# A change to a kernel

A Trainium2 kernel in Tile. Each change is traced through the code before it is run; then its result is given, and at the end why.

## The inputs

From the reference program:

~~~python
D_MODEL = 1024
BATCH = 1
SEQ = 512
DEPTH = 2
GRID_W = 64
CTX_LEN = 256
N_BRANCH = 4
BRANCH_W = 512
RW_HEADS = 8
RW_HEAD = 64
RW_C = RW_HEADS * RW_HEAD
RW_DECAY_LORA = 64
RW_ICLR_LORA = 64
RW_GN_EPS = 64e-5
RW_SHIFT_W = 3 * RW_C + RW_DECAY_LORA + RW_ICLR_LORA
CONV_CH = 512
CONV_K = 31
CONV_LN_EPS = 1e-5
WA_HEADS = 8
WA_KV_HEADS = 2
WA_HEAD = 64
WA_GROUP = WA_HEADS // WA_KV_HEADS
WINDOW = 128
BLOCK = 128
WA_SCALE = WA_HEAD ** -0.5
MLA_HEADS = 8
MLA_Q_RANK = 256
MLA_KV_RANK = 128
MLA_NOPE = 64
MLA_ROPE = 32
MLA_V = 64
MLA_SCALE = (MLA_NOPE + MLA_ROPE) ** -0.5
ROPE_BASE = 10000.0
NORM_EPS = 1e-6
IN_SPLITS = (
    ("rw", RW_SHIFT_W),
    ("cv_glu", 2 * CONV_CH),
    ("wa_q", WA_HEADS * WA_HEAD),
    ("wa_k", WA_KV_HEADS * WA_HEAD),
    ("wa_v", WA_KV_HEADS * WA_HEAD),
    ("mla_dq", MLA_Q_RANK),
    ("mla_dkv", MLA_KV_RANK),
    ("mla_kr", MLA_ROPE),
    ("z", N_BRANCH * BRANCH_W),
    ("gate", N_BRANCH * D_MODEL),
)
~~~

The reference program's inputs, by name, type and shape:

~~~text
x: float32 [1, 512, 1024]
c: float32 [1, 1024]
ctx: float32 [1, 256, 1024]
c_ctx: float32 [1024]
norm_w: float32 [2, 1024]
ada_w: float32 [2, 1024, 3072]
ada_b: float32 [2, 3072]
w_in: float32 [2, 1024, 10016]
rwkv_mu: float32 [2, 1664]
rwkv_w0: float32 [2, 2, 512]
rwkv_w_up: float32 [2, 2, 64, 512]
rwkv_a0: float32 [2, 2, 512]
rwkv_a_up: float32 [2, 2, 64, 512]
rwkv_k_k: float32 [2, 512]
rwkv_k_a: float32 [2, 512]
rwkv_r_k: float32 [2, 8, 64]
rwkv_gn_w: float32 [2, 512]
rwkv_gn_b: float32 [2, 512]
conv_w: float32 [2, 31, 512]
conv_b: float32 [2, 512]
conv_ln_w: float32 [2, 512]
conv_ln_b: float32 [2, 512]
attn_sink: float32 [2, 8]
mla_q_norm: float32 [2, 256]
mla_q_up: float32 [2, 256, 768]
mla_kv_norm: float32 [2, 128]
mla_kv_up: float32 [2, 128, 1024]
w_branch: float32 [2, 4, 512, 1024]
w_out: float32 [2, 1024, 1024]
final_norm_w: float32 [1024]
~~~

## The kernel

This version passes the check below. Parts that the changes do not touch are left out, as marked.

~~~python
import math
from contextlib import ExitStack
import numpy as np
import concourse.bass as bass
import concourse.tile as tile
from concourse import mybir
F32 = mybir.dt.float32
F32R = mybir.dt.float32r
BF16 = mybir.dt.bfloat16
AF = mybir.ActivationFunctionType
ALU = mybir.AluOpType
AX = mybir.AxisListType
PSUM = bass.MemoryType.PSUM
DRAM = bass.MemoryType.DRAM
D = 1024
KT = 8
TC, TX = 256, 512
TT_ = TC + TX
NL = 2
SEG_C, SEG_X = (0, TC), (TC, TT_)
C0 = math.exp(-0.5)
NCH = TT_ // 64
NCC = TC // 64
GT, GC, NG = 256, 4, 3
TILES = {}
def _tile_columns():
    cols = []
    def add(name, lst):
        TILES[name] = len(cols)
        cols.append(list(lst) + [-1] * (128 - len(lst)))
# ... lines 31 to 62 left out
def branch_rows(b, i):
    if b == 2:
        return list(range(64 * i, 64 * i + 64)) + list(range(64 * (4 + i), 64 * (4 + i) + 64))
    return list(range(128 * i, 128 * i + 128))
COLS = _tile_columns()
NT = len(COLS)
PAR = {}
def _par_layout():
    off = 0
    for name, n in (("nw", 8), ("adab", 24), ("mu", 13), ("w0", 8), ("a0", 8), ("kk", 4), ("ka", 4),
                    ("rk", 4), ("gnw", 4), ("gnb", 4), ("cb", 4), ("clw", 4), ("clb", 4), ("qn", 2),
                    ("kvn", 1), ("sink", 8), ("cw", 124), ("fnw", 8)):
        PAR[name] = (off, n)
        off += n
    return off
NPAR = _par_layout()
CST = {}
def _constants():
# ... lines 81 to 83 left out
    def add(name, a):
        nonlocal off
        CST[name] = (off, a.shape[1])
        parts.append(a.astype(f))
        off += a.shape[1]
# ... lines 89 to 92 left out
    add("mask", np.tile(np.concatenate([strict, incl], 1), (2, 1)))
    add("blk", np.kron(np.eye(2), np.ones((64, 64))))
    add("ones", np.ones((128, 128)))
    add("eye2", np.tile(np.eye(64), (2, 1)))
    add("scan", np.tile((np.arange(GT) % 64 != 0).astype(f)[None], (128, 1)))
    add("sel", (np.arange(128)[:, None] % 32 == np.arange(2)[None, :]).astype(f))
    return np.concatenate(parts, 1)
CONST = _constants()
NCONST = CONST.shape[1]
def _rope_tables():
# ... lines 103 to 105 left out
    def tab(q4):
        freqs = (np.float32(10000.0) ** (-np.arange(q4, dtype=f) / f(q4))).astype(f)
        cos, sin = np.zeros((4 * q4, TX), f), np.zeros((4 * q4, TX), f)
        for h in range(2):
            ang = pos[h][None, :] * freqs[:, None]
            for m in range(2):
                rows = slice(2 * q4 * h + q4 * m, 2 * q4 * h + q4 * (m + 1))
                cos[rows] = np.cos(ang)
                sin[rows] = np.sin(ang) * (-1 if m == 0 else 1)
        return cos, sin
# ... lines 116 to 125 left out
    return np.concatenate([np.tile(c, (2, 1)), np.tile(s, (2, 1)), m, rot, lo, hi], 1).astype(f)
ROPE = _rope_tables()
def pack(inp):
    f = np.float32
    A = {k: np.asarray(v) for k, v in inp.items()}
# ... lines 131 to 151 left out
    def put(name, a):
        o, n = PAR[name]
        par[:, :, o:o + n] = a.reshape(NL, n, 128).transpose(0, 2, 1)
# ... lines 155 to 169 left out
class Net:
    def __init__(self, es, tc, a, out, taps=None):
        self.es, self.tc, self.nc, self.a, self.out = es, tc, tc.nc, a, out
        self.taps = taps or {}
        self.uid = 0
        nc = self.nc
        self.cp = es.enter_context(tc.tile_pool(name="const", bufs=1))
        self.hp = es.enter_context(tc.tile_pool(name="hx", bufs=KT))
        self.wp = es.enter_context(tc.tile_pool(name="w", bufs=2))
        self.ps = es.enter_context(tc.tile_pool(name="ps", bufs=1, space=PSUM))
        self.dr = es.enter_context(tc.tile_pool(name="dr", bufs=1, space=DRAM))
        self.cst = self.cp.tile([128, NCONST], F32, name="cst")
        nc.sync.dma_start(self.cst, a["cst"])
    def n(self, s):
        self.uid += 1
        return f"{s}_{self.uid}"
    def c(self, name):
        o, n = CST[name]
        return self.cst[:, o:o + n]
    def pm(self, name, i=0, n=1):
        o, _ = PAR[name]
        return self.par[:, o + i:o + i + n]
    def pd(self, n=512):
        return self.ps.tile([128, n], F32, tag="d", name=self.n("d"), bufs=2)
    def psum(self, tag, shape, bufs):
        return self.pp.tile(shape, F32, tag=tag, name=self.n(tag), bufs=bufs)
    def pA(self, shape):
        return self.psum("A", shape, 3)
    def pB(self, shape):
        return self.psum("B", shape, 2)
    def pE(self, shape):
        return self.psum("E", shape, 1)
    def pS(self):
        return self.psum("S", [128, 1024], 2)
    def pT(self, shape):
        return self.psum("T", shape, 1)
    def tap(self, name, ap):
        if name in self.taps:
            self.nc.sync.dma_start(self.taps[name], ap)
    def split_w(self, src, n=1024):
        nc, tc = self.nc, self.tc
        out = []
        for o in range(0, n, 512):
            raw = self.wp.tile([128, 512], F32, tag="raw", name=self.n("raw"), bufs=3)
            hi = self.wp.tile([128, 512], F32R, tag="wh", name=self.n("wh"), bufs=3)
            lo = self.wp.tile([128, 512], F32R, tag="wl", name=self.n("wl"), bufs=3)
            with tc.high_priority(1000000):
                nc.sync.dma_start(raw, src[:, o:o + 512])
                nc.scalar.copy(hi, raw)
                nc.gpsimd.tensor_tensor(out=lo, in0=raw, in1=hi.bitcast(F32), op=ALU.subtract)
            out.append((hi, lo))
        return out
    def mm3(self, ps, wh, wl, xh, xl, first, last):
        mm = self.nc.tensor.matmul
        mm(ps, lhsT=wh, rhs=xh, start=first, stop=False)
        mm(ps, lhsT=wh, rhs=xl, start=False, stop=False)
        mm(ps, lhsT=wl, rhs=xh, start=False, stop=last)
    def dense(self, w, xs, segs):
        outs = []
        nk = len(xs)
        for s0, s1 in segs:
            ps = self.pd(s1 - s0)
            outs.append(ps)
            for h, (wh, wl) in enumerate(w):
                for i in range(4):
                    k, c = 4 * h + i, slice(128 * i, 128 * i + 128)
                    self.mm3(ps, wh[:, c], wl[:, c], xs[k][0][:, s0:s1], xs[k][1][:, s0:s1], k == 0, k == nk - 1)
        return outs
    def proj(self, l, name, segs):
        return self.dense(self.split_w(self.a["w_in"][l, TILES[name]]), self.hx, segs)
    def silu_c(self, xp):
        nc, cp = self.nc, self.cp
        cT = xp.tile([128, 16], F32, name="cT")
        nc.sync.dma_start(cT, self.a["cT"])
        th = xp.tile([128, 16], F32, name="cth")
        nc.scalar.activation(th, cT, AF.Tanh, scale=0.5)
        nc.vector.tensor_scalar(out=th, in0=th, scalar1=0.5, scalar2=0.5, op0=ALU.mult, op1=ALU.add)
        self.sc = cp.tile([128, KT, 32], F32, name="silc")
        nc.vector.memset(self.sc, 0.0)
        nc.vector.tensor_tensor(out=self.sc[:, :, 0:2], in0=cT.rearrange("p (k j) -> p k j", j=2),
                                in1=th.rearrange("p (k j) -> p k j", j=2), op=ALU.mult)
    def ada(self, pool, bufs, psum, l, fts, mod, par):
        nc = self.nc
        for ft in fts:
            bank = psum([128, 130])
            ps, pm = bank[:, :128], bank[:, 128:]
            for h in range(2):
                raw = pool.tile([128, 512], F32, tag="araw", name=self.n("ada"), bufs=bufs)
# ... lines 258 to 261 left out
            s = pool.tile([128, 128], F32, tag="adas", name=self.n("adas"), bufs=min(bufs, 2))
# ... lines 263 to 267 left out
    def ada_later(self, n=1):
        for _ in range(min(n, len(self.later))):
            self.ada(self.gp, 1, self.pT, *self.later.pop(0))
    def layer_params(self, l):
        nc, cp = self.nc, self.cp
        par = cp.tile([128, NPAR], F32, tag="par", name=f"par{l}", bufs=2)
        nc.sync.dma_start(par, self.a["par"][l])
        mod = cp.tile([128, 24, 2], F32, tag="mod", name=f"mod{l}", bufs=2)
        return par, mod
    def derived(self):
        nc = self.nc
        d = self.cp.tile([128, 64], F32, tag="dpar", name=self.n("dpar"), bufs=1)
        self.dp = {}
        off = 0
        for name, src, m, b in (("mu1", "mu", -1.0, 1.0), ("muh", "mu", 0.5, 0.0), ("w0h", "w0", 0.5, 0.0),
                                ("a0h", "a0", 0.5, 0.0), ("ka1", "ka", -0.5, 1.0), ("kah", "ka", 0.5, 0.0)):
            n = PAR[src][1]
            nc.vector.tensor_scalar(out=d[:, off:off + n], in0=self.pm(src, 0, n), scalar1=m, scalar2=b,
                                    op0=ALU.mult, op1=ALU.add)
            self.dp[name] = d[:, off:off + n]
            off += n
    def rstd(self, pool, sqs, scale, eps, segs, nm):
        nc = self.nc
        out = pool.tile([128, TT_], F32, tag="rstd", name=self.n(nm), bufs=1)
        for s0, s1 in segs:
            ps = self.pB([128, s1 - s0])
            for i, sq in enumerate(sqs):
                nc.tensor.matmul(ps, lhsT=self.c("ones"), rhs=sq[:, s0:s1], start=i == 0, stop=i == len(sqs) - 1)
            nc.vector.tensor_scalar(out=out[:, s0:s1], in0=ps, scalar1=scale, scalar2=eps, op0=ALU.mult, op1=ALU.add)
            nc.scalar.activation(out[:, s0:s1], out[:, s0:s1], AF.Sqrt)
            nc.vector.reciprocal(out[:, s0:s1], out[:, s0:s1])
        return out
    def norm_mod(self, l, xt):
        nc, tc = self.nc, self.tc
        with tc.tile_pool(name=f"nm{l}", bufs=2, reuse_waits="tile") as pool:
            A = self.cp.tile([128, KT, 2], F32, tag="modA", name=self.n("modA"), bufs=1)
            sqs = []
            for k in range(KT):
                sq = pool.tile([128, TT_], F32, tag="sq", name=self.n("sq"), bufs=2)
# ... lines 307 to 310 left out
            for k in range(KT):
                nc.vector.scalar_tensor_tensor(out=A[:, k], in0=self.mod[:, 8 + k, :], scalar=1.0,
                                               in1=self.pm("nw", k, 1).to_broadcast([128, 2]), op0=ALU.add, op1=ALU.mult)
                hi = self.hp.tile([128, TT_], F32R, tag="hxh", name=self.n("hxh"))
                lo = self.hp.tile([128, TT_], F32R, tag="hxl", name=self.n("hxl"))
                t = pool.tile([128, TT_], F32, tag="hxt", name=self.n("hxt"), bufs=3)
# ... lines 317 to 324 left out
    def shift_mix(self, rp, pss, segs, m, o):
        nc = self.nc
        for ps, (s0, s1) in zip(pss, segs):
            n = s1 - s0
            f = rp.tile([128, TX + 2], F32, tag="f", name=self.n("f"), bufs=1)
            nc.gpsimd.memset(f[:, 0:n + 2:n + 1], 0.0)
            nc.scalar.copy(f[:, 1:1 + n], ps)
            nc.gpsimd.tensor_tensor(out=o[:, s0:s1], in0=f[:, 0:n], in1=f[:, 2:2 + n], op=ALU.add)
            nc.scalar.activation(f[:, 1:1 + n], f[:, 1:1 + n], AF.Identity, scale=self.dp["mu1"][:, m:m + 1])
            nc.vector.scalar_tensor_tensor(out=o[:, s0:s1], in0=o[:, s0:s1], scalar=self.dp["muh"][:, m:m + 1],
                                           in1=f[:, 1:1 + n], op0=ALU.mult, op1=ALU.add)
    def rwkv(self, l, rp):
        nc = self.nc
        self.last = l == NL - 1
        both = (SEG_C, SEG_X)
        wa = rp.tile([128, TT_], F32, tag="wa", name=self.n("wa"), bufs=1)
# ... lines 341 to 344 left out
        def fill(n):
            for _ in range(min(n, len(units))):
                units.pop(0)()
        self.rwkv_proj(l, rp, 0)
        st = self.rwkv_state(l, rp, 0)
# ... lines 350 to 376 left out
    def rwkv_proj(self, l, rp, p):
        nc = self.nc
        both = (SEG_C, SEG_X)
        for i, nm in ((1, "k"), (2, "v"), (0, "r")):
            segs = (SEG_X,) if self.last and nm == "r" else both
            t = rp.tile([128, TT_], F32, tag="stg", name=self.n("stg"), bufs=1)
            self.shift_mix(rp, self.proj(l, f"{nm}{p}", segs), segs, 4 * i + p, t)
            d = self.dr.tile([128, TT_], F32, tag=f"{nm}mix", name=self.n(f"{nm}mix"), bufs=4)
            self.rkv[nm, p] = d
            nc.sync.dma_start(d[:, segs[0][0]:TT_], t[:, segs[0][0]:TT_])
    def rwkv_state(self, l, rp, p):
        nc = self.nc
        st = {"p": p, "KB": {}, "KR": {}, "v2": {}, "M": None, "o": {}, "c": None}
        st["wup"] = rp.tile([128, 2, 128], F32, tag="wup", name=self.n("wup"), bufs=1)
        nc.sync.dma_start(st["wup"], self.a["w_up"][l].rearrange("p (d c) -> p d c", d=2)[:, :, 128 * p:128 * p + 128])
        st["Dl"] = rp.tile([128, 2, NCH], F32, tag="Dl", name=self.n("Dl"), bufs=2)
        st["bon"] = self.dr.tile([128, TT_], F32, tag="bon", name=self.n("bon"), bufs=2)
        return st
    def rwkv_prep(self, rp, g, wa, st):
        nc = self.nc
        p = st["p"]
        s0, s1 = GT * g, GT * g + GT
        n = GT
        readout = not (self.last and g == 0)
        for x in ((0,) if g == 0 else (1, 2) if g == 1 else ()):
            st["KB"][x] = rp.tile([128, 2, GC, 2, 64], F32, tag="KB", name=self.n("KB"), bufs=4)
            st["KR"][x] = rp.tile([128, GC, 2, 2, 64], F32, tag="KR", name=self.n("KR"), bufs=4)
            st["v2"][x] = rp.tile([128, GC, 2, 64], F32, tag="v2", name=self.n("v2"), bufs=4)
        dest = (g, (0, 2, 1)[g])
        ch = lambda ap: ap.rearrange("p (c t) -> p c t", t=64)
        T = lambda nm, tag="tmp", bufs=4: rp.tile([128, GT], F32, tag=tag, name=self.n(nm), bufs=bufs)
        V, S, P = nc.vector, nc.scalar, nc.gpsimd
        col = lambda nm, i: self.pm(nm, i)
        dcol = lambda nm, i: self.dp[nm][:, i:i + 1]
        Dl = st["Dl"]
# ... lines 412 to 416 left out
        P.tensor_copy(st["v2"][dest[0]][:, :, 1, :], ch(v))
        S.copy(st["v2"][dest[1]][:, :, 0, :], ch(v)[:, ::-1, ::-1])
        sq = T("sq")
        S.activation(sq, k, AF.Square, scale=col("kk", p))
        ps = self.pE([128, n])
        nc.tensor.matmul(ps, lhsT=self.c("blk"), rhs=sq, start=True, stop=True)
        inv = T("inv")
        V.tensor_scalar(out=inv, in0=ps, scalar1=1e-24, scalar2=None, op0=ALU.max)
# ... lines 425 to 427 left out
        V.scalar_tensor_tensor(out=kk, in0=k, scalar=col("kk", p), in1=inv, op0=ALU.mult, op1=ALU.mult)
        kx, ky = T("kx"), T("ky")
        V.tensor_scalar(out=kx, in0=k, scalar1=dcol("kah", p), scalar2=None, op0=ALU.mult)
        V.tensor_scalar(out=ky, in0=k, scalar1=dcol("ka1", p), scalar2=None, op0=ALU.mult)
        kds = []
        for d in range(2):
# ... lines 434 to 452 left out
            L = T("L")
            V.tensor_tensor_scan(out=L, data0=self.c("scan"), data1=lw, initial=0.0, op0=ALU.mult, op1=ALU.add)
            E = rp.tile([128, GC, 65], F32, tag="E", name=self.n("E"), bufs=1)
# ... lines 456 to 475 left out
    def rwkv_gram(self, rp, st):
# ... lines 477 to 479 left out
        for c in range(0, NCH, 2):
            x, cl = c // GC, c % GC
            KB, KR = st["KB"][x], st["KR"][x]
            w = 64 if (self.last and x == 0) else 128
            G = rp.tile([128, 2, 2, 2, 128], F32, tag="G", name=self.n("G"), bufs=NCH // 2 + 1)
# ... lines 485 to 498 left out
    def rwkv_inverse(self, rp, st):
        nc = self.nc
        V, S, P = nc.vector, nc.scalar, nc.gpsimd
        Gs = st["G"]
        nb = 2 * NCH
        T = lambda nm, tag: rp.tile([128, 32, 32], F32, tag=tag, name=self.n(nm), bufs=1)
        AT, B, X = T("AT", "AT"), T("B", "B"), T("X", "X")
        P.memset(AT[:, :, nb:32], 0.0)
        for x, G in enumerate(Gs):
# ... lines 508 to 513 left out
        V.transpose(out=flat(B), in_=flat(AT))
        P.memset(X, 0.0)
        P.memset(flat(X)[:, ::33], 1.0)
        tmp = rp.tile([128, 256], F32, tag="Xt", name=self.n("Xt"), bufs=1)
# ... lines 518 to 523 left out
        U, TA = T("U", "AT"), T("TA", "B")
        V.transpose(out=TA.rearrange("p q s -> p s q"), in_=X)
        V.transpose(out=U.rearrange("p q t -> p t q"), in_=X.rearrange("p s t -> p t s"))
        Y = T("Y", "X")
        TM = rp.tile([128, nb, 64], F32, tag="TM", name=self.n("TM"), bufs=1)
# ... lines 529 to 535 left out
        for q0, q1 in ((0, 16), (16, 24)):
            ps = self.pA([128, q1 - q0, 32])
            for q in range(q0, q1):
                for d in range(2):
                    a, b = slice(64 * d, 64 * d + 32), slice(64 * d + 32, 64 * d + 64)
                    nc.tensor.matmul(ps[b, q - q0, :], lhsT=Gq[q // 4][a, q % 4, d, 32:64], rhs=TA[a, q, :],
                                     start=True, stop=True)
            for d in range(2):
                b = slice(64 * d + 32, 64 * d + 64)
                S.copy(Y[b, q0:q1, :], ps[b])
            ps = self.pA([128, q1 - q0, 32])
            for q in range(q0, q1):
                for d in range(2):
                    a, b = slice(64 * d, 64 * d + 32), slice(64 * d + 32, 64 * d + 64)
                    nc.tensor.matmul(ps[a, q - q0, :], lhsT=Y[b, q, :], rhs=TM[b, q, 32:64], start=True, stop=True)
            for d in range(2):
                a = slice(64 * d, 64 * d + 32)
                S.mul(TM[a, q0:q1, 32:64], ps[a], -1.0)
    def rwkv_chunk(self, rp, st, c):
        cur = st["c"] or self.chunk_front(rp, st, c)
        st["c"] = self.chunk_front(rp, st, c + 2) if c + 2 < NCH else None
        self.chunk_back(rp, st, c, *cur)
    def chunk_front(self, rp, st, c):
        nc = self.nc
        V, S, mm = nc.vector, nc.scalar, nc.tensor.matmul
        half = (slice(0, 64), slice(64, 128))
        ident = self.c("ident")
        g, cl = c // GC, c % GC
        KB, KR, v2, G, TM = st["KB"][g], st["KR"][g], st["v2"][g], st["G"][c // 2], st["TM"]
        T = lambda nm, shape, bufs=2: rp.tile(shape, F32, tag=nm, name=self.n(nm), bufs=bufs)
        psa = self.pA([128, 2, 2, 128])
        psb = self.pA([128, 2, 2, 128])
        for i in range(2):
            for d in range(2):
                nc.tensor.transpose(psa[:, i, d], KB[:, d, cl + i].rearrange("p a b -> p (a b)"), ident)
        for i in range(2):
            nc.tensor.transpose(psb[:, 0, i], KR[:, cl + i, 0].rearrange("p a b -> p (a b)"), ident)
            nc.tensor.transpose(psb[:, 1, i], v2[:, cl + i].rearrange("p a b -> p (a b)"), ident)
        KBt = T("KBt", [128, 2, 2, 2, 64])
        X = T("Xc", [128, 2, 2, 128], 1)
        VU = T("VU", [128, 2, 2, 2, 64])
        S.copy(KBt.rearrange("p i d j n -> p (i d j n)"), psa.rearrange("p i d n -> p (i d n)"))
        S.copy(X[:, :, :, 0:64], psb[:, 0].rearrange("p i (j n) -> p i j n", j=2))
        for d in range(2):
            h = half[1 - d]
            V.tensor_copy(VU[h, d], psb[h, 1].rearrange("p i (j v) -> p i j v", j=2))
        ps = self.pA([128, 2, 2, 64])
        for i in range(2):
            for j in range(2):
                for d in range(2):
                    h = half[1 - d]
                    mm(ps[half[d], i, j], lhsT=G[h, j, i, d, 0:64], rhs=VU[h, d, i, j], start=True, stop=True)
        S.mul(X[:, :, :, 64:128], ps, -1.0)
        ps = self.pA([128, 2, 2, 128])
        for i in range(2):
            for j in range(2):
                for d in range(2):
                    h = half[d]
                    mm(ps[h, i, j], lhsT=TM[h, 2 * c + 2 * j + i, :], rhs=X[h, i, j, :], start=True, stop=True)
        W = T("W", [128, 2, 2, 64], 1)
        V.tensor_copy(W, ps[:, :, :, 0:64])
        for d in range(2):
            h = half[d]
            S.copy(VU[h, d], ps[h, :, :, 64:128])
        return KBt, VU, W
    def chunk_back(self, rp, st, c, KBt, VU, W):
        nc, tc = self.nc, self.tc
        V, S, mm = nc.vector, nc.scalar, nc.tensor.matmul
        half = (slice(0, 64), slice(64, 128))
        g, cl = c // GC, c % GC
        KR, G, Dl = st["KR"][g], st["G"][c // 2], st["Dl"]
        T = lambda nm, shape, bufs=2: rp.tile(shape, F32, tag=nm, name=self.n(nm), bufs=bufs)
        read = not (self.last and g == 0)
        PT = T("PT", [128, 2, 2, 64])
        RT = T("RT", [128, 2, 2, 64])
        pps = [self.pB([128, 2, 2, 64]) for d in range(2)]
        for x in range(2 if read else 1):
            for i in range(2):
                for j in range(2):
                    for d in range(2):
                        h = half[d]
                        mm(pps[d][half[j], x, i], lhsT=W[h, i, j],
                           rhs=G[h, j, i, d, 64:128] if x else KBt[h, i, d, j], start=True, stop=True)
        for d, pp in enumerate(pps):
            V.tensor_tensor(out=PT[:, d], in0=self.c("eye2").unsqueeze(1).to_broadcast([128, 2, 64]), in1=pp[:, 0],
                            op=ALU.subtract)
            if read:
                V.tensor_tensor(out=RT[:, d], in0=KR[:, cl:cl + 2, 1, d, :], in1=pp[:, 1], op=ALU.subtract)
        ps = self.pB([128, 2, 2, 64])
        for i in range(2):
            for d in range(2):
                for j in range(2):
                    mm(ps[half[j], d, i], lhsT=KBt[:, i, d, j], rhs=VU[:, d, i, j], start=True, stop=True)
        Q = T("Q", [128, 2, 2, 64])
        V.tensor_tensor(out=Q, in0=ps, in1=Dl[:, :, c:c + 2].unsqueeze(3).to_broadcast([128, 2, 2, 64]), op=ALU.mult)
        Ms = []
        for i in range(2):
            M = st["M"]
            Ms.append(M)
            if c + i == NCH - 1:
                break
            if M is None:
                st["M"] = Q[:, :, 0]
                continue
            pm = self.pB([128, 2, 64])
            for d in range(2):
                for j in range(2):
                    mm(pm[half[j], d], lhsT=PT[half[j], d, i], rhs=M[half[j], d], start=True, stop=True)
            M2 = T("M", [128, 2, 64], 2)
            for d in range(2):
                V.scalar_tensor_tensor(out=M2[:, d], in0=pm[:, d], scalar=Dl[:, d, c + i:c + i + 1], in1=Q[:, d, i],
                                       op0=ALU.mult, op1=ALU.add)
            st["M"] = M2
        if not read:
            return
        po = self.pB([128, 2, 2, 64])
        with tc.manual_schedule(engines={mybir.EngineType.PE}):
            for i in range(2):
                m0 = Ms[i]
                for d in range(2):
                    for j in range(2):
                        mm(po[half[j], d, i], lhsT=VU[:, d, i, j], rhs=G[:, j, i, d, 64:128],
                           start=True, stop=m0 is None)
                    if m0 is not None:
                        for j in range(2):
                            mm(po[half[j], d, i], lhsT=m0[half[j], d], rhs=RT[half[j], d, i], start=False, stop=True)
        sg, e0, e1 = (0, 0, NCC) if g == 0 else (1, NCC, NCH)
        if c == e0:
            st["o"][sg] = rp.tile([128, 64 * (e1 - e0)], F32, tag=f"o{sg}", name=self.n("o"), bufs=1)
        o = st["o"][sg]
        for d in range(2):
# ... lines 667 to 669 left out
            if c < (e0 + e1) // 2:
                S.copy(dst, po[:, d])
            else:
                V.tensor_tensor(out=dst, in0=dst, in1=po[:, d], op=ALU.add)
    def rwkv_post(self, rp, p, st):
        nc = self.nc
        V, S = nc.vector, nc.scalar
        for g in range(1 if self.last else 0, NG):
# ... lines 678 to 681 left out
            ps = self.pB([128, n])
            nc.tensor.matmul(ps, lhsT=self.c("blk"), rhs=x, start=True, stop=True)
            V.scalar_tensor_tensor(out=x, in0=ps, scalar=-1.0 / 64, in1=x, op0=ALU.mult, op1=ALU.add)
            sq = rp.tile([128, n], F32, tag="gsq", name=self.n("gsq"), bufs=1)
            S.activation(sq, x, AF.Square)
            ps = self.pB([128, n])
            nc.tensor.matmul(ps, lhsT=self.c("blk"), rhs=sq, start=True, stop=True)
            V.tensor_scalar(out=sq, in0=ps, scalar1=1.0 / 64, scalar2=64e-5, op0=ALU.mult, op1=ALU.add)
            S.activation(sq, sq, AF.Sqrt)
            V.reciprocal(sq, sq)
            V.tensor_tensor(out=x, in0=x, in1=sq, op=ALU.mult)
            S.activation(x, x, AF.Identity, bias=self.pm("gnb", p), scale=self.pm("gnw", p))
            bv = rp.tile([128, n], F32, tag="gsq", name=self.n("bl"), bufs=1)
            nc.sync.dma_start(bv, st["bon"][:, s0:s1])
            V.tensor_tensor(out=x, in0=x, in1=bv, op=ALU.add)
            nc.sync.dma_start(self.y[0][:, p, s0:s1], x)
    def side_units(self, l, rp):
        nc = self.nc
        V, S = nc.vector, nc.scalar
        both = (SEG_C, SEG_X)
        full = both if l < NL - 1 else (SEG_X,)
        self.sp, self.cv = {}, {}
        def store(name, t, segs):
            self.sp[name] = self.dr.tile([128, TT_], F32, tag="sp" + name, name=self.n("sp" + name), bufs=1)
            s0, s1 = segs[0][0], segs[-1][1]
            nc.sync.dma_start(self.sp[name][:, s0:s1], t[:, s0:s1])
        def plain(name, segs):
            t = rp.tile([128, TT_], F32, tag="stg", name=self.n("stg"), bufs=1)
            for ps, (s0, s1) in zip(self.proj(l, name, segs), segs):
                S.copy(t[:, s0:s1], ps)
            store(name, t, segs)
        def glu(i):
            t = rp.tile([128, TT_], F32, tag="stg", name=self.n("stg"), bufs=1)
            for ps, (s0, s1) in zip(self.proj(l, f"gb{i}", full), full):
                S.activation(t[:, s0:s1], ps, AF.Tanh, scale=0.5)
            for ps, (s0, s1) in zip(self.proj(l, f"ga{i}", full), full):
                V.scalar_tensor_tensor(out=t[:, s0:s1], in0=t[:, s0:s1], scalar=1.0, in1=ps,
                                       op0=ALU.add, op1=ALU.mult)
            store(f"u{i}", t, full)
            self.conv_taps(l, rp, i)
        def gate(b, i):
            t = rp.tile([128, TT_], F32, tag="stg", name=self.n("stg"), bufs=1)
            for ps, (s0, s1) in zip(self.proj(l, f"z{b}{i}", full), full):
                S.activation(t[:, s0:s1], ps, AF.Tanh, scale=0.5)
                V.scalar_tensor_tensor(out=t[:, s0:s1], in0=t[:, s0:s1], scalar=1.0, in1=ps,
                                       op0=ALU.add, op1=ALU.mult)
            store(f"z{b}{i}", t, full)
# ... lines 729 to 733 left out
    def conv_taps(self, l, rp, i):
        nc, tc = self.nc, self.tc
        V, S = nc.vector, nc.scalar
        with tc.high_priority(-1000000):
            self.cv[i] = self.dr.tile([128, TT_], F32, tag=f"cv{i}", name=self.n("cv"), bufs=1)
            for s0, s1 in (SEG_C, SEG_X) if l < NL - 1 else (SEG_X,):
                n = s1 - s0
                u = rp.tile([128, TX + 30], F32, tag="cu", name=self.n("cu"), bufs=1)
# ... lines 742 to 744 left out
                acc = rp.tile([128, TX], F32, tag="cacc", name=self.n("cacc"), bufs=1)[:, :n]
# ... lines 746 to 752 left out
    def conv_norm(self, l, cp):
        nc = self.nc
        V, S = nc.vector, nc.scalar
        segs = (SEG_X, SEG_C) if l < NL - 1 else (SEG_X,)
        ln = self.cp.tile([128, 8], F32, tag="lnh", name=self.n("lnh"), bufs=1)
        o = PAR["clw"][0]
        V.tensor_scalar(out=ln, in0=self.par[:, o:o + 8], scalar1=0.5, scalar2=None, op0=ALU.mult)
        y = self.y[1]
        for s0, s1 in segs:
            n = s1 - s0
            xs = []
            for i in range(4):
                x = cp.tile([128, TX], F32, tag="cx", name=self.n("cx"), bufs=4)[:, :n]
# ... lines 766 to 772 left out
            for i in range(4):
                V.scalar_tensor_tensor(out=xs[i], in0=ps, scalar=-1.0 / 512, in1=xs[i], op0=ALU.mult, op1=ALU.add)
                sq = cp.tile([128, TX], F32, tag="ctmp", name=self.n("csq"), bufs=1)[:, :n]
                S.activation(sq, xs[i], AF.Square)
                nc.tensor.matmul(pv, lhsT=self.c("ones"), rhs=sq, start=i == 0, stop=i == 3)
            r = cp.tile([128, TX], F32, tag="crs", name=self.n("crs"), bufs=1)[:, :n]
# ... lines 779 to 781 left out
            for i in range(4):
# ... lines 783 to 785 left out
                th = cp.tile([128, TX], F32, tag="ctmp", name=self.n("cth"), bufs=1)[:, :n]
# ... lines 787 to 789 left out
    def softmax(self, ap, rows, scale, sink=None):
        nc = self.nc
        V, S = nc.vector, nc.scalar
        n = len(rows)
        st = ap.tile([128, 6, 4], F32, tag="st", name=self.n("st"), bufs=3)
        m, nm, tot, e = st[:, 0], st[:, 1], st[:, 2], st[:, 3]
        for i, (scores, P) in enumerate(rows):
# ... lines 797 to 809 left out
        for i, (_, P) in enumerate(rows):
            V.tensor_scalar(out=P, in0=P, scalar1=st[:, 4, i:i + 1], scalar2=None, op0=ALU.mult)
    def pt_copy(self, out, in_):
        self.alt = getattr(self, "alt", 0) + 1
        if self.alt % 2:
            self.nc.scalar.copy(out, in_)
        else:
            self.nc.vector.tensor_copy(out, in_)
    def window(self, l, ap):
        nc = self.nc
        V, S, P_ = nc.vector, nc.scalar, nc.gpsimd
        both = (SEG_C, SEG_X)
        full = both if l < NL - 1 else (SEG_X,)
        ident = self.c("ident")
        rt = ap.tile([128, 2 * TX + 384], F32, tag="rope", name=self.n("rope"), bufs=1)
# ... lines 825 to 827 left out
        mk = ap.tile([128, 3, 128], BF16, tag="wmask", name=self.n("wmask"), bufs=1)
        V.tensor_copy(mk[:, 0:2], rt[:, 2 * TX + 128:].rearrange("p (a b) -> p a b", a=2))
        V.tensor_copy(mk[:, 2], ident)
        sk8 = self.cp.tile([128, 8], F32, tag="sk8", name=self.n("sk8"), bufs=1)
        V.tensor_scalar(out=sk8, in0=self.pm("sink", 0, 8), scalar1=8.0, scalar2=None, op0=ALU.mult)
        def rope(x):
            ps = self.pS()[:, :TX]
            nc.tensor.matmul(ps, lhsT=rot, rhs=x, start=True, stop=True)
            t = ap.tile([128, TX], F32, tag="rtmp", name=self.n("rtmp"), bufs=1)
            V.tensor_tensor(out=t, in0=ps, in1=sin, op=ALU.mult)
            V.tensor_tensor(out=x, in0=x, in1=cos, op=ALU.mult)
            P_.tensor_tensor(out=x, in0=x, in1=t, op=ALU.add)
        k = ap.tile([128, TT_], F32, tag="ak", name=self.n("ak"), bufs=1)
        nc.sync.dma_start(k, self.sp["ak"])
        rope(k[:, TC:])
        v = ap.tile([128, TT_], F32, tag="av", name=self.n("av"), bufs=1)
        nc.sync.dma_start(v, self.sp["av"])
        vt = ap.tile([128, 6, 128], F32, tag="avt", name=self.n("avt"), bufs=1)
# ... lines 846 to 866 left out
        def readout(Ps, kblocks, kv, acc, dst):
            rows = slice(64 * kv, 64 * kv + 64)
            for x, kb in enumerate(kblocks):
# ... lines 870 to 872 left out
                PT = ap.tile([128, 512], F32, tag="aPT", name=self.n("aPT"), bufs=2)
# ... lines 874 to 876 left out
            if kv:
                st = ap.tile([128, 4, 128], F32, tag="aO", name=self.n("aO"), bufs=1)
                S.copy(st, acc)
                nc.sync.dma_start(dst, st)
        for seg in full[::-1]:
# ... lines 882 to 884 left out
            for i in range(4):
                q = ap.tile([128, TX], F32, tag="aq", name=self.n("aq"), bufs=4)[:, :s1 - s0]
# ... lines 887 to 891 left out
            for b in range(nb):
# ... lines 893 to 895 left out
                for kv in range(2):
                    rows = slice(64 * kv, 64 * kv + 64)
                    Ps = [ap.tile([128, 640], F32, tag="aP", name=self.n("aP"), bufs=8)[:, :128 * len(kblocks)]
# ... lines 899 to 908 left out
    def hilo(self, pool, src, tag, rows=128, bufs=1):
        n = src.shape[-1]
        hi = pool.tile([128, n], F32R, tag=tag + "h", name=self.n(tag + "h"), bufs=bufs)
        lo = pool.tile([128, n], F32R, tag=tag + "l", name=self.n(tag + "l"), bufs=bufs)
        self.nc.scalar.copy(hi[:rows], src)
        self.nc.vector.tensor_tensor(out=lo[:rows], in0=src, in1=hi[:rows].bitcast(F32), op=ALU.subtract)
        return hi, lo
    def mla(self, l, ap):
        nc = self.nc
        V, S, P_ = nc.vector, nc.scalar, nc.gpsimd
        both = (SEG_C, SEG_X)
        full = both if l < NL - 1 else (SEG_X,)
        ident = self.c("ident")
        rp = ap.tile([128, TX], F32, tag="rope", name=self.n("ropem"), bufs=1)
        nc.sync.dma_start(rp, self.a["rope"][:, 2 * TX:3 * TX])
        def load(name, s0, s1, tag):
            t = ap.tile([128, s1 - s0], F32, tag=tag, name=self.n(name), bufs=1)
            nc.sync.dma_start(t, self.sp[name][:, s0:s1])
            return t
        def weights(src, tag):
            w = ap.tile([128, src.shape[-1]], F32, tag="mPT", name=self.n("mw"), bufs=2)
            nc.sync.dma_start(w, src)
            return self.hilo(ap, w, tag)
        def normed(names, s0, s1, par):
            xs = [load(nm, s0, s1, tag) for nm, tag in zip(names, ("mqh", "mql"))]
            n = s1 - s0
            r = ap.tile([128, n], F32, tag="mO", name=self.n("mrs"), bufs=1)
            ps = self.pS()[:, :n]
            for i, x in enumerate(xs):
                sq = ap.tile([128, n], F32, tag="mtmp", name=self.n("msq"), bufs=1)
# ... lines 939 to 946 left out
        ckh = ap.tile([128, TT_], F32R, tag="ckh", name=self.n("ckh"), bufs=1)
        ckl = ap.tile([128, TT_], F32R, tag="ckl", name=self.n("ckl"), bufs=1)
        for s0, s1 in both:
# ... lines 950 to 952 left out
        vt = ap.tile([128, 6, 512], F32, tag="mvt", name=self.n("mvt"), bufs=1)
# ... lines 954 to 959 left out
        Kh = ap.tile([128, TT_], F32R, tag="mKh", name=self.n("mKh"), bufs=1)
        Kl = ap.tile([128, TT_], F32R, tag="mKl", name=self.n("mKl"), bufs=1)
        rr = slice(64, 96)
        kr = load("kr", TC, TT_, "mqh")
        t = ap.tile([128, TX], F32, tag="mtmp", name=self.n("mt"), bufs=1)
        V.tensor_tensor(out=t[rr], in0=kr[96:128], in1=rp[96:128], op=ALU.mult)
        V.tensor_tensor(out=kr[rr], in0=kr[rr], in1=rp[rr], op=ALU.mult)
        V.tensor_tensor(out=kr[rr], in0=kr[rr], in1=t[rr], op=ALU.add)
        S.copy(Kh[rr, TC:], kr[rr])
        V.tensor_tensor(out=Kl[rr, TC:], in0=kr[rr], in1=Kh[rr, TC:].bitcast(F32), op=ALU.subtract)
        kc = load("kr", 0, TC, "mqh")
        S.copy(Kh[rr, :TC], kc[rr])
        V.tensor_tensor(out=Kl[rr, :TC], in0=kc[rr], in1=Kh[rr, :TC].bitcast(F32), op=ALU.subtract)
        pending = []
        def readout(Ps, h, nb, nk, s0, s1):
# ... lines 975 to 977 left out
            for kb in range(nk):
# ... lines 979 to 981 left out
                PT = ap.tile([128, n], F32, tag="mPT", name=self.n("mPT"), bufs=2)
# ... lines 983 to 985 left out
            st = ap.tile([128, n], F32, tag="mO", name=self.n("mO"), bufs=1)
            S.copy(st[rows], acc[rows])
            nc.sync.dma_start(self.y[3][rows, h // 2, s0:s1], st[rows])
        for s0, s1 in full[::-1]:
# ... lines 990 to 995 left out
            for hp in range(4):
                qw = weights(self.a["q_up"][l][:, 512 * hp:512 * hp + 512], "mw")
                kuh, kul = weights(self.a["kv_up"][l][:, 128 * hp:128 * hp + 128], "mku")
                for hh in range(2):
# ... lines 1000 to 1012 left out
                    qf = ap.tile([128, n], F32, tag="mtmp", name=self.n("mqf"), bufs=1)
# ... lines 1014 to 1021 left out
                    def scores(b):
                        bs = slice(128 * b, 128 * b + 128)
                        ps = self.pS()
                        for k0 in range(0, t1, 512):
                            k1 = min(k0 + 512, t1)
                            self.mm3(ps[:, k0:k1], qh[0:96, bs], ql[0:96, bs], Kh[0:96, k0:k1], Kl[0:96, k0:k1], True, True)
                        return ps[:, :t1]
                    Ps = []
                    for b in range(nb):
                        P = ap.tile([128, TT_], F32, tag="mP", name=self.n("mP"), bufs=7)[:, :t1]
# ... lines 1032 to 1038 left out
    def merge(self, l, mp, gp, order):
        nc = self.nc
        V, S, P_ = nc.vector, nc.scalar, nc.gpsimd
# ... lines 1042 to 1044 left out
        for b in order:
            us = []
            for i in range(4):
                y = gp.tile([128, TT_], F32, tag="yl", name=self.n("yl"), bufs=1)
                nc.sync.dma_start(y[:, t0:t1], self.y[b][:, i, t0:t1])
                zt = gp.tile([128, TT_], F32, tag="zt", name=self.n("zt"), bufs=1)
                nc.sync.dma_start(zt[:, t0:t1], self.sp[f"z{b}{i}"][:, t0:t1])
                V.tensor_tensor(out=zt[:, t0:t1], in0=zt[:, t0:t1], in1=y[:, t0:t1], op=ALU.mult)
                uh = gp.tile([128, TT_], F32R, tag="uh", name=self.n("uh"), bufs=4)
                ul = gp.tile([128, TT_], F32R, tag="ul", name=self.n("ul"), bufs=4)
# ... lines 1055 to 1057 left out
            for f in range(8):
                th = gp.tile([128, TT_], F32, tag="gt", name=self.n("gt"), bufs=2)
# ... lines 1060 to 1063 left out
                if first:
                    m[f] = mp.tile([128, TT_], F32, tag="m", name=self.n("m"), bufs=8)
# ... lines 1066 to 1072 left out
        for f in range(8):
            hi = self.hp.tile([128, TT_], F32R, tag="hxh", name=self.n("mh"))
            lo = self.hp.tile([128, TT_], F32R, tag="hxl", name=self.n("ml"))
# ... lines 1076 to 1078 left out
        g = self.cp.tile([128, 8, 2], F32, tag="g4", name=self.n("g4"), bufs=1)
        V.tensor_scalar(out=g, in0=self.mod[:, 16:24, :], scalar1=0.25, scalar2=None, op0=ALU.mult)
        xn = []
        for f in range(8):
            x = gp.tile([128, TT_], F32, tag="yl", name=self.n("xr"), bufs=1)
            nc.sync.dma_start(x[:, t0:t1], self.x_res[f][:, t0:t1])
            o = mp.tile([128, TT_], F32, tag="m", name=self.n("xn"), bufs=8)
# ... lines 1086 to 1091 left out
    def run(self):
        nc, tc, a = self.nc, self.tc, self.a
        self.y = [self.dr.tile([128, 4, TT_], F32, name=f"y{b}") for b in range(4)]
        xt, held = [], ExitStack()
        xp = held.enter_context(tc.tile_pool(name="x0", bufs=1))
        self.silu_c(xp)
        for k in range(KT):
            t = xp.tile([128, TT_], F32, name=f"x{k}")
# ... lines 1100 to 1103 left out
        for l in range(NL):
            self.par, self.mod = nxt
            self.derived()
            with tc.tile_pool(name=f"ps0{l}", bufs=1, space=PSUM, reuse_waits="tile") as self.pp:
# ... lines 1108 to 1111 left out
            with tc.tile_pool(name=f"p1{l}", bufs=4, reuse_waits="tile") as rp, \
                    tc.tile_pool(name=f"ps1{l}", bufs=1, space=PSUM, reuse_waits="tile") as self.pp:
# ... lines 1114 to 1120 left out
            mp = held.enter_context(tc.tile_pool(name=f"m{l}", bufs=1, reuse_waits="tile"))
            with tc.tile_pool(name=f"g{l}", bufs=1, reuse_waits="tile") as gp:
                self.gp = gp
                with tc.tile_pool(name=f"ps2{l}", bufs=1, space=PSUM, reuse_waits="tile") as self.pp:
                    with tc.tile_pool(name=f"w{l}", bufs=1, reuse_waits="tile") as ap:
                        self.conv_norm(l, ap)
                        self.window(l, ap)
                    with tc.tile_pool(name=f"l{l}", bufs=1, reuse_waits="tile") as ap:
# ... lines 1129 to 1133 left out
            if l < NL - 1:
                x1 = self.dr.tile([KT, 128, TT_], F32, name="x1")
# ... lines 1136 to 1138 left out
        with tc.tile_pool(name="fin", bufs=1, reuse_waits="tile") as fp, \
                tc.tile_pool(name="psf", bufs=1, space=PSUM, reuse_waits="tile") as self.pp:
            sqs = []
            for k in range(KT):
                sq = fp.tile([128, TT_], F32, tag="sq", name=self.n("fsq"), bufs=2)
# ... lines 1144 to 1146 left out
            for k in range(KT):
                t = fp.tile([128, TX], F32, tag="fo", name=self.n("fo"), bufs=2)
# ... lines 1149 to 1152 left out
FILL = (4, 5, 5, 8, 8)
WA_SCALE = 64 ** -0.5
MLA_SCALE = 96 ** -0.5
def kernel(**inputs):
# ... lines 1157 to 1160 left out
    aps = {k: nc.dram_tensor(f"in_{k}", v.shape, mybir.dt.from_np(v.dtype), kind="ExternalInput").ap()
           for k, v in arrays.items()}
    out = nc.dram_tensor("out_y", (KT, 128, TX), F32, kind="ExternalOutput").ap()
# ... lines 1164 to 1169 left out
~~~

## The check

Each version is built for the chip and then run in the instruction-level simulator with its race detector on. The run must end, and the outputs must be finite and agree with the reference within bounds. A version can fail by a data race, a semaphore race, a deadlock, NaN or inf, wrong values, a read of memory that it has not written, or a refusal by the build. The simulator fills memory that was never written with NaN and refuses most reads of bytes that still belong to an earlier tile. Tile gives a tile its slot at its first write; tiles of one tag take their slots in the order in which the code first writes them, while other ready work may be reordered; a deadlock over slots is found when the kernel is built.

## Change 1, to the kernel above

~~~diff
--- before.py
+++ after.py
@@ -196,9 +196,11 @@
     def pA(self, shape):
         return self.psum("A", shape, 3)
     def pB(self, shape):
-        return self.psum("B", shape, 2)
+        return self.psum("B", shape, 1)
     def pE(self, shape):
         return self.psum("E", shape, 1)
+    def pO(self, shape):
+        return self.psum("O", shape, 1)
     def pS(self):
         return self.psum("S", [128, 1024], 2)
     def pT(self, shape):
@@ -290,7 +292,7 @@
         nc = self.nc
         out = pool.tile([128, TT_], F32, tag="rstd", name=self.n(nm), bufs=1)
         for s0, s1 in segs:
-            ps = self.pB([128, s1 - s0])
+            ps = self.psum("R", [128, s1 - s0], 2)
             for i, sq in enumerate(sqs):
                 nc.tensor.matmul(ps, lhsT=self.c("ones"), rhs=sq[:, s0:s1], start=i == 0, stop=i == len(sqs) - 1)
             nc.vector.tensor_scalar(out=out[:, s0:s1], in0=ps, scalar1=scale, scalar2=eps, op0=ALU.mult, op1=ALU.add)
@@ -557,98 +559,73 @@
         self.chunk_back(rp, st, c, *cur)
     def chunk_front(self, rp, st, c):
         nc = self.nc
-        V, S, mm = nc.vector, nc.scalar, nc.tensor.matmul
         half = (slice(0, 64), slice(64, 128))
         ident = self.c("ident")
         g, cl = c // GC, c % GC
-        KB, KR, v2, G, TM = st["KB"][g], st["KR"][g], st["v2"][g], st["G"][c // 2], st["TM"]
+        KB, v2 = st["KB"][g], st["v2"][g]
         T = lambda nm, shape, bufs=2: rp.tile(shape, F32, tag=nm, name=self.n(nm), bufs=bufs)
         psa = self.pA([128, 2, 2, 128])
-        psb = self.pA([128, 2, 2, 128])
+        psb = self.pA([128, 2, 128])
         for i in range(2):
             for d in range(2):
                 nc.tensor.transpose(psa[:, i, d], KB[:, d, cl + i].rearrange("p a b -> p (a b)"), ident)
         for i in range(2):
-            nc.tensor.transpose(psb[:, 0, i], KR[:, cl + i, 0].rearrange("p a b -> p (a b)"), ident)
-            nc.tensor.transpose(psb[:, 1, i], v2[:, cl + i].rearrange("p a b -> p (a b)"), ident)
+            nc.tensor.transpose(psb[:, i], v2[:, cl + i].rearrange("p a b -> p (a b)"), ident)
         KBt = T("KBt", [128, 2, 2, 2, 64])
-        X = T("Xc", [128, 2, 2, 128], 1)
         VU = T("VU", [128, 2, 2, 2, 64])
-        S.copy(KBt.rearrange("p i d j n -> p (i d j n)"), psa.rearrange("p i d n -> p (i d n)"))
-        S.copy(X[:, :, :, 0:64], psb[:, 0].rearrange("p i (j n) -> p i j n", j=2))
+        nc.scalar.copy(KBt.rearrange("p i d j n -> p (i d j n)"), psa.rearrange("p i d n -> p (i d n)"))
         for d in range(2):
             h = half[1 - d]
-            V.tensor_copy(VU[h, d], psb[h, 1].rearrange("p i (j v) -> p i j v", j=2))
-        ps = self.pA([128, 2, 2, 64])
-        for i in range(2):
-            for j in range(2):
-                for d in range(2):
-                    h = half[1 - d]
-                    mm(ps[half[d], i, j], lhsT=G[h, j, i, d, 0:64], rhs=VU[h, d, i, j], start=True, stop=True)
-        S.mul(X[:, :, :, 64:128], ps, -1.0)
-        ps = self.pA([128, 2, 2, 128])
-        for i in range(2):
-            for j in range(2):
-                for d in range(2):
-                    h = half[d]
-                    mm(ps[h, i, j], lhsT=TM[h, 2 * c + 2 * j + i, :], rhs=X[h, i, j, :], start=True, stop=True)
-        W = T("W", [128, 2, 2, 64], 1)
-        V.tensor_copy(W, ps[:, :, :, 0:64])
-        for d in range(2):
-            h = half[d]
-            S.copy(VU[h, d], ps[h, :, :, 64:128])
-        return KBt, VU, W
-    def chunk_back(self, rp, st, c, KBt, VU, W):
+            nc.vector.tensor_copy(VU[h, d], psb[h].rearrange("p i (j v) -> p i j v", j=2))
+        return KBt, VU
+    def chunk_back(self, rp, st, c, KBt, VU):
         nc, tc = self.nc, self.tc
-        V, S, mm = nc.vector, nc.scalar, nc.tensor.matmul
+        V, S, P, mm = nc.vector, nc.scalar, nc.gpsimd, nc.tensor.matmul
         half = (slice(0, 64), slice(64, 128))
         g, cl = c // GC, c % GC
-        KR, G, Dl = st["KR"][g], st["G"][c // 2], st["Dl"]
+        KR, G, TM, Dl = st["KR"][g], st["G"][c // 2], st["TM"], st["Dl"]
         T = lambda nm, shape, bufs=2: rp.tile(shape, F32, tag=nm, name=self.n(nm), bufs=bufs)
         read = not (self.last and g == 0)
-        PT = T("PT", [128, 2, 2, 64])
-        RT = T("RT", [128, 2, 2, 64])
-        pps = [self.pB([128, 2, 2, 64]) for d in range(2)]
-        for x in range(2 if read else 1):
-            for i in range(2):
-                for j in range(2):
-                    for d in range(2):
-                        h = half[d]
-                        mm(pps[d][half[j], x, i], lhsT=W[h, i, j],
-                           rhs=G[h, j, i, d, 64:128] if x else KBt[h, i, d, j], start=True, stop=True)
-        for d, pp in enumerate(pps):
-            V.tensor_tensor(out=PT[:, d], in0=self.c("eye2").unsqueeze(1).to_broadcast([128, 2, 64]), in1=pp[:, 0],
-                            op=ALU.subtract)
-            if read:
-                V.tensor_tensor(out=RT[:, d], in0=KR[:, cl:cl + 2, 1, d, :], in1=pp[:, 1], op=ALU.subtract)
-        ps = self.pB([128, 2, 2, 64])
-        for i in range(2):
-            for d in range(2):
-                for j in range(2):
-                    mm(ps[half[j], d, i], lhsT=KBt[:, i, d, j], rhs=VU[:, d, i, j], start=True, stop=True)
-        Q = T("Q", [128, 2, 2, 64])
-        V.tensor_tensor(out=Q, in0=ps, in1=Dl[:, :, c:c + 2].unsqueeze(3).to_broadcast([128, 2, 2, 64]), op=ALU.mult)
         Ms = []
         for i in range(2):
             M = st["M"]
             Ms.append(M)
+            D = Dl[:, :, c + i:c + i + 1]
+            z, u, q = self.pB([128, 2, 64]), self.pB([128, 2, 64]), self.pB([128, 2, 64])
+            with tc.manual_schedule(engines={mybir.EngineType.PE}):
+                for j in range(2):
+                    for d in range(2):
+                        h = half[1 - d]
+                        mm(z[half[d], j], lhsT=G[h, j, i, d, 0:64], rhs=VU[h, d, i, j], start=True, stop=M is None)
+                    if M is not None:
+                        for d in range(2):
+                            mm(z[half[d], j], lhsT=KR[half[j], cl + i, 0, d, :], rhs=M[half[j], d],
+                               start=False, stop=True)
+            X = T("Xc", [128, 2, 64])
+            S.mul(X, z, -1.0)
+            for j in range(2):
+                for d in range(2):
+                    h = half[d]
+                    mm(u[h, j], lhsT=TM[h, 2 * c + 2 * j + i, :], rhs=X[h, j], start=True, stop=True)
+            S.copy(VU[half[0], 0, i], u[half[0]])
+            V.tensor_copy(VU[half[1], 1, i], u[half[1]])
             if c + i == NCH - 1:
                 break
-            if M is None:
-                st["M"] = Q[:, :, 0]
-                continue
-            pm = self.pB([128, 2, 64])
             for d in range(2):
                 for j in range(2):
-                    mm(pm[half[j], d], lhsT=PT[half[j], d, i], rhs=M[half[j], d], start=True, stop=True)
-            M2 = T("M", [128, 2, 64], 2)
+                    mm(q[half[j], d], lhsT=KBt[:, i, d, j], rhs=VU[:, d, i, j], start=True, stop=True)
+            st["M"] = M2 = T("M", [128, 2, 64], 3)
+            if M is None:
+                V.tensor_tensor(out=M2, in0=q, in1=D.to_broadcast([128, 2, 64]), op=ALU.mult)
+                continue
+            MD = T("MD", [128, 2, 64])
+            P.tensor_tensor(out=MD, in0=M, in1=D.to_broadcast([128, 2, 64]), op=ALU.mult)
             for d in range(2):
-                V.scalar_tensor_tensor(out=M2[:, d], in0=pm[:, d], scalar=Dl[:, d, c + i:c + i + 1], in1=Q[:, d, i],
+                V.scalar_tensor_tensor(out=M2[:, d], in0=q[:, d], scalar=D[:, d], in1=MD[:, d],
                                        op0=ALU.mult, op1=ALU.add)
-            st["M"] = M2
         if not read:
             return
-        po = self.pB([128, 2, 2, 64])
+        po = self.pO([128, 2, 2, 64])
         with tc.manual_schedule(engines={mybir.EngineType.PE}):
             for i in range(2):
                 m0 = Ms[i]
@@ -658,7 +635,8 @@
                            start=True, stop=m0 is None)
                     if m0 is not None:
                         for j in range(2):
-                            mm(po[half[j], d, i], lhsT=m0[half[j], d], rhs=RT[half[j], d, i], start=False, stop=True)
+                            mm(po[half[j], d, i], lhsT=m0[half[j], d], rhs=KR[half[j], cl + i, 1, d, :],
+                               start=False, stop=True)
         sg, e0, e1 = (0, 0, NCC) if g == 0 else (1, NCC, NCH)
         if c == e0:
             st["o"][sg] = rp.tile([128, 64 * (e1 - e0)], F32, tag=f"o{sg}", name=self.n("o"), bufs=1)
@@ -679,12 +657,12 @@
             s0, s1 = GT * g, GT * g + GT
             b = 0 if g == 0 else s0 - TC
             x = st["o"][min(g, 1)][:, b:b + n]
-            ps = self.pB([128, n])
+            ps = self.pO([128, n])
             nc.tensor.matmul(ps, lhsT=self.c("blk"), rhs=x, start=True, stop=True)
             V.scalar_tensor_tensor(out=x, in0=ps, scalar=-1.0 / 64, in1=x, op0=ALU.mult, op1=ALU.add)
             sq = rp.tile([128, n], F32, tag="gsq", name=self.n("gsq"), bufs=1)
             S.activation(sq, x, AF.Square)
-            ps = self.pB([128, n])
+            ps = self.pO([128, n])
             nc.tensor.matmul(ps, lhsT=self.c("blk"), rhs=sq, start=True, stop=True)
             V.tensor_scalar(out=sq, in0=ps, scalar1=1.0 / 64, scalar2=64e-5, op0=ALU.mult, op1=ALU.add)
             S.activation(sq, sq, AF.Sqrt)
~~~

### Trace

1. The diff, hunk by hunk.
- Hunk 1: tag "B" goes from 2 slots to 1; new tag "O" with 1 slot.
- Hunk 2: `rstd` takes its PSUM from new tag "R", 2 slots.
- Hunk 3, `chunk_front`: `psb` shrinks to [128,2,128]; the `KR` transposes, `X`, `W` and two matmul groups go; `VU[half[1-d], d]` is still filled.
- Hunk 3, `chunk_back`: `PT`, `RT`, `Q`, `pps` go; per `i`, tiles `z`, `u`, `q` of tag "B", [128,2,64] each; `Xc` 2 slots, `M` 3 slots, `MD` on GpSimd; `po` moves to "O".
- Hunk 4: the second `po` group reads `KR[half[j], cl + i, 1, d, :]` in place of `RT`.
- Hunk 5: both `rwkv_post` tiles move to "O".

2. Does PSUM fit? In `ps1`: A 3, B 1, E 1, O 1, plus "d" 2 in the outer pool: 8 banks, as before (3+2+1+2). "R" has the 2 slots that "B" had in `rstd`. Other users of `pB` may sit in lines that are left out; they cannot be counted.

3. Do `z`, `u`, `q` deadlock on one slot? A slot is given at first write. Order: `z` written by matmuls, read by `S.mul(X, z, -1.0)`; `u` needs `X`, so `z` is finished; `u` is read by the two copies into `VU`; `q` reads `VU[:, d, i, j]`, so `u` is finished; `q` is read by the Vector ops that make `M2`, which the next `z` reads. The chain is serial and each tile is released before its successor's first write. At c=10, i=1 (NCH=12) the `break` leaves `q` unwritten, so it never asks for the slot. No cycle.

4. Does "M" with 3 slots suffice? c=0: `Ms=[None, M_a]`, tiles M_a, M_b made. c=2: `Ms=[M_b, M_c]`, M_c and M_d made; `po` reads M_b, M_c while M_d exists: three live. c=4 makes M_e, which needs M_b released by `po` of c=2; that `po` depends on nothing from c=4. "O" is freed by the copy or add into `dst`. `bufs=3` closes it.

5. Who writes what `z`, `u`, `q` read? `VU[half[1-d], d]` comes from `chunk_front`; `VU[half[d], d, i]` from the two new copies, before `q`. `z` is written on all 128 partitions for both j, so `X` is whole. `KR[..., 0, d, :]` and `KR[..., 1, d, :]` were read by the old code through the transpose and `RT`. `M` is read only when not None. Both `MD` inputs are SBUF, legal for GpSimd. `u[half[0]]` on Scalar and `u[half[1]]` on Vector share a bank in different quadrants, and Tile orders same-bank pairs of two engines in one tensor.

6. Is the algebra kept? Old: u0 = TM'(−G'V), W = TM'K, M2 = D(M − KB'W·M + KBt'[V;u0]). New: u = −TM'(G'V + K·M) = u0 − W·M, and M2 = D·q + D·M with q = KBt'[V;u]: the same. Readout old: VU'G + M'(R − W'G); new: [V;u]'G + M'R, where u carries −W·M. They agree. `po` sees the updated `VU` for both i.

7. Are the written-bits right in `z`? j=0: d=0 starts on partitions 0-63, d=1 on 64-127, columns 0-63; each clears the bank bits on its own quadrants. The `start=False` pair then adds at the same columns with bits set. j=1 starts clear bits again, data of j=0 stays and is complete. The `manual_schedule` holds this order. The sums are right if the writes do not overlap in time.

8. Can those writes overlap? Row and output partitions of the `z` sequence, for c=0, i=1 (first trip with M):
- j=0: G d=0, rows 64-127 → out 0-63; G d=1, rows 0-63 → out 64-127; KR d=0, rows 0-63 → out 0-63; KR d=1, rows 0-63 → out 64-127.
- j=1: G d=0, rows 64-127 → out 0-63; G d=1, rows 0-63 → out 64-127; KR d=0, rows 64-127 → out 0-63; KR d=1, rows 64-127 → out 64-127.

All operands are 64 rows by 64 columns, so one tiling mode. Matmul 1 (row tile 64) and matmul 3 (row tile 0) write the same bytes of `z[0:64, 0]`. Matmuls 6 and 8 do the same on `z[64:128, 1]`; 3 and 5, and 4 and 8, share bank and quadrant from different row tiles. The Trainium skill, "PSUM — Partial Sum Buffer", states that two TensorE writes from different row tiles of one mode into one bank and quadrant collide, and that software must synchronise them. The Trainium skill, "TensorE: Matmul & The Clock Gate", states that matmuls start and end in program order, yet those on distinct row groups run concurrently, a few nanoseconds apart. Order alone therefore does not separate them. Tile gives two TensorE instructions queue order only.

9. Does any printed line put a wait between matmuls 1 and 3? Matmul 3 needs `M`, written by Vector; a wait on that orders it after Vector, not after matmul 1. Matmul 1 waits for the slot, freed by the Vector reads of the previous `q`, the same ops that write `M2`; so `M` is ready before matmul 1 starts, and all eight issue back to back. `manual_schedule` fixes order and shows no wait. The overlap stands on every trip with M.

10. Did the old code avoid this pattern? `pps` was one tile per `d`: rows `half[d]`, outputs `half[j]`, so each row tile had its own bank. The old `ps[half[d], i, j]` with rows `half[1-d]`, `pm` with rows `half[j]` to out `half[j]`, and the inverse matmuls each tie one row tile to one output range. In `po`, a 128-row matmul and a 64-row one share bytes, across two modes, with `m0[half[j]]` tied to out `half[j]`; hunk 4 keeps that shape. The removed `pps` split was the guard, and `z` has none.

11. The rest. `u`: rows `h` to out `h`, no mixing. `q`: all 128 rows. Both follow `z` in the bank through Scalar or Vector dependencies. In `rwkv_post` the first "O" tile is read by `scalar_tensor_tensor` before `sq` exists, so one slot serves. SBUF shrinks, apart from one "M" slot and `MD`, 512 bytes per slot.

12. Weighing. Space, slots, coverage and algebra close, so the build should pass. The one open fault is in `z`: different row tiles writing one bank and quadrant with only queue order between them, first at c=0, i=1. The forecast is a PSUM bank conflict reported as a data race; a pass is the next likeliest outcome, should the builder insert a wait not visible in the code.

Verdict before the run: it fails with a data race (chance of passing: 27 in 100).

### Result

The version failed with a data race.

~~~text
PsumBankConflict: PSUM bank conflict (core 0): PE WRITE(B_438_2553) and the earlier PE WRITE(B_438_2553) both use PSUM bank 6, partitions 0-31, and nothing orders them: the earlier instruction is PE instruction #1118 and engine PE is only synchronized with PE instructions through #1107. PSUM collision: two Tensor Engine matmuls from different row tiles (stationary operands at SBUF partitions 64 and 0, tiling mode 64x64) write the same PSUM bank quadrant (partitions 0-63 and 0-63) without ordering. The PE array runs different row tiles of one tiling mode concurrently; on trn2 this is NRT error 1004 (PSUM_COLLISION) at 4 or more fp32 columns per matmul and silently wrong sums at 1-2 columns.
Prior Instruction I-2558 :  PE Matmult wait:S[DVE_49]>=343 out=[dt.float32@B_438_2553_set:[[128, 64], [1, 64]]] in=[dt.float32@VU_428_2512_set+32896:[[512, 64], [1, 64]], dt.float32@G_236_1072_set+65792:[[1024, 64], [1, 64]]] start_tensor_calc=True stop_tensor_calc=False tile_size=(64, 64) tile_position=(64, 0) 
Current Instruction I-2560 :  PE Matmult out=[dt.float32@B_438_2553_set:[[128, 64], [1, 64]]] in=[dt.float32@M_437_2551_set:[[128, 64], [1, 64]], dt.float32@KR_153_833_set+256:[[1024, 64], [1, 64]]] start_tensor_calc=False stop_tensor_calc=True tile_size=(64, 64) tile_position=(0, 0) 
~~~

## Trying a fix

Step 8 found it: I-2558 is its matmul 1, row position 64, and I-2560 its matmul 3, row position 0, both on partitions 0-63 of B_438_2553, bank 6. A repair must give mismatched row tiles another bank; the pairs with d == j are exactly those.

~~~diff
--- before.py
+++ after.py
@@ -593,15 +593,21 @@
             D = Dl[:, :, c + i:c + i + 1]
             z, u, q = self.pB([128, 2, 64]), self.pB([128, 2, 64]), self.pB([128, 2, 64])
+            zk = None if M is None else self.pA([128, 2, 64])
             with tc.manual_schedule(engines={mybir.EngineType.PE}):
                 for j in range(2):
                     for d in range(2):
                         h = half[1 - d]
-                        mm(z[half[d], j], lhsT=G[h, j, i, d, 0:64], rhs=VU[h, d, i, j], start=True, stop=M is None)
+                        mm(z[half[d], j], lhsT=G[h, j, i, d, 0:64], rhs=VU[h, d, i, j],
+                           start=True, stop=M is None or d == j)
                     if M is not None:
                         for d in range(2):
-                            mm(z[half[d], j], lhsT=KR[half[j], cl + i, 0, d, :], rhs=M[half[j], d],
-                               start=False, stop=True)
+                            zo = zk if d == j else z
+                            mm(zo[half[d], j], lhsT=KR[half[j], cl + i, 0, d, :], rhs=M[half[j], d],
+                               start=d == j, stop=True)
             X = T("Xc", [128, 2, 64])
             S.mul(X, z, -1.0)
+            if M is not None:
+                for j in range(2):
+                    V.tensor_tensor(out=X[half[j], j], in0=X[half[j], j], in1=zk[half[j], j], op=ALU.subtract)
             for j in range(2):
                 for d in range(2):
~~~

In z, outputs 0-63 now come only from row tile 64 and outputs 64-127 only from row tile 0; in zk each half comes from its own row tile. The two subtractions restore the missing terms. No bank is added: zk shares the three A slots, and its Vector reads release it. The sum rounds slightly differently. The remaining risk is a slot cycle on A or a later fault hidden so far; passing is likely. Chance of passing: 83 in 100.

The patched version deadlocked.

~~~text
DeadlockException: Deadlock detected!
Tile dpar_3059_16286 (needed by I-16287, InstTensorScalarPtr from kernel.py::287) is waiting for a slot of tag 'dpar' of pool 'const' (bufs=1); all of that tag's slots are held by dpar_1_105.
Tile lnh_4485_23430 (needed by I-23431, InstTensorScalarPtr from kernel.py::743) is waiting for a slot of tag 'lnh' of pool 'const' (bufs=1); all of that tag's slots are held by lnh_1573_8860.
Tile sk8_4502_23499 (needed by I-23500, InstTensorScalarPtr from kernel.py::816) is waiting for a slot of tag 'sk8' of pool 'const' (bufs=1); all of that tag's slots are held by sk8_1604_8990.
Tile TM_605_3356 (needed by I-3357, InstMemset from kernel.py::533) is waiting for a slot of tag 'TM' of pool 'p10' (bufs=1); all of that tag's slots are held by TM_261_1249.
[cut]
~~~

### A second try, on top of the first

The collision was not reached again: the build now stops on slots, so the first patch fell short in where it put zk. The first three printed waits look downstream; TM_605 waits for TM_261, which the chunks still read. The message is cut before any PSUM tag. Change 1 alone did build, and the first patch adds only one slot demand, zk on tag A inside the PE manual_schedule block. That tag also holds psa and psb, which need several transposes and copies each. Likely the fixed block waits for an A slot whose holder still needs a matmul behind it. A repair must take zk out of that block and off tag A. Tag B serves: S.mul frees z before zk, and the subtractions free zk before u.

~~~diff
--- before.py
+++ after.py
@@ -593,5 +593,4 @@
             D = Dl[:, :, c + i:c + i + 1]
             z, u, q = self.pB([128, 2, 64]), self.pB([128, 2, 64]), self.pB([128, 2, 64])
-            zk = None if M is None else self.pA([128, 2, 64])
             with tc.manual_schedule(engines={mybir.EngineType.PE}):
                 for j in range(2):
@@ -601,11 +600,12 @@
                            start=True, stop=M is None or d == j)
                     if M is not None:
-                        for d in range(2):
-                            zo = zk if d == j else z
-                            mm(zo[half[d], j], lhsT=KR[half[j], cl + i, 0, d, :], rhs=M[half[j], d],
-                               start=d == j, stop=True)
+                        mm(z[half[1 - j], j], lhsT=KR[half[j], cl + i, 0, 1 - j, :], rhs=M[half[j], 1 - j],
+                           start=False, stop=True)
             X = T("Xc", [128, 2, 64])
             S.mul(X, z, -1.0)
             if M is not None:
+                zk = self.pB([128, 2, 64])
+                for j in range(2):
+                    mm(zk[half[j], j], lhsT=KR[half[j], cl + i, 0, j, :], rhs=M[half[j], j], start=True, stop=True)
                 for j in range(2):
                     V.tensor_tensor(out=X[half[j], j], in0=X[half[j], j], in1=zk[half[j], j], op=ALU.subtract)
~~~

The B chain becomes z, S.mul, zk, two subtractions, u, copies, q, Vector, next z: serial, with one live tile at a time. Reusing the slot puts a wait between row tiles that differ, and inside z and zk each quadrant has one row tile. Tag A is as in change 1, which built. The risk is that the cut message hides another cycle, or that values or a race never reached before now fail. Chance of passing: 82 in 100.

The patched version passed the check.

The run confirms that `zk` on tag "B", written after `S.mul`, cures the conflict and builds; the patched version was not run on a chip. It gives up half of the `KR` accumulation in PSUM and any overlap of `zk` with `z`. Leaving the block and leaving tag "A" were not tried apart, so "must" in "must take zk out of that block and off tag A" is unproven, as is the "Likely" cycle. "A repair must give mismatched row tiles another bank" in the first try is too strict: tag "B" has one slot, so `zk` reuses the bank of `z`, and the wait on `S.mul` separates them. "copies each" is false: `psa` has one.

## Why change 1 failed

The Trainium skill, "PSUM — Partial Sum Buffer", gives the rule: TensorE writes from different row tiles of one mode into one bank and quadrant need explicit ordering. Before the change, the G product had its own tile, rows `half[1 - d]` to `half[d]`, and the `KR` product never shared that tile.

The first patch met a second fault, a deadlock over slots, which is found when the kernel is built. The rule there is that a slot is given at a tile's first write, so when all of a tag's slots are held, the work that frees at least one of them must not depend on the tile that waits for it. With `zk` on tag "B" the printed chain satisfies this. Which part of the first placement closed the cycle, the tag or the block, is open.

A chip would be harmed by the version with change 1: these matmuls write 64 fp32 columns, and at 4 or more the measured outcome is error 1004.

The trace in hindsight. Step 8 decided it: its matmuls 1 and 3 are the reported pair. Step 9 is confirmed, since the second matmul waits on nothing, which settles the doubt in step 12 about a hidden wait. The last sentence of step 10 names the wrong guard: the `pps` split kept apart the products of `W`, while what kept this G product safe was its own tile `ps`, in which each output half has one row tile. Step 2 could not count `pB` users in left-out lines; the build of change 1 succeeded, so its banks and slots (steps 2 to 4) held. That count did not carry over to a further tile on tag "A", as the deadlock showed. Step 5 named no writer of `KR` and argued from the old code's reads of it; the writes are in lines that are left out. The other pairs in step 8 were not reported; the patched version has none of them unordered. The values of the failing version were never compared, but the patched version keeps the recurrence of step 6 and, for `d != j`, the accumulation of step 7, and its outputs passed.

To carry over. When a change merges matmuls into one PSUM tile or accumulation group, list each matmul's operand start partition against its output bank and quadrant. Two row tiles of one tiling mode that meet in the same bank and quadrant need separate banks or quadrants, or a wait or an explicit drain, since program order does not separate them. When the cure adds a tile, trace its tag's slots again.
